# A change to a kernel

A Trainium2 kernel in raw Bass. Each change is traced through the code before it is run; then its result is given, and at the end why.

## The inputs

From the reference program:

~~~python
D_MODEL = 1024
BATCH = 1
SEQ = 2048
DEPTH = 1
MIX_W = 256
N_BRANCH = 4
CONV_A = 3
SC_HEADS = 4
POOL_WINDOWS = (2, 4, 8, 16)
POOL_GROUPS = len(POOL_WINDOWS)
POOL_GC = MIX_W // POOL_GROUPS
S5_GROUP_CH = 16
S5_GROUPS = MIX_W // S5_GROUP_CH
S5_STATE = 64
S5_EIG_CLIP = -1e-4
LRU_HEADS = 4
LRU_HD = MIX_W // LRU_HEADS
LRU_CONV = 4
LRU_C = 8.0
COLS_A = 3 * MIX_W
COLS_B = MIX_W
COLS_C = MIX_W
COLS_D = 2 * MIX_W
IN_COLS = COLS_A + COLS_B + COLS_C + COLS_D
N_GROUPS = 4
EXP_PER_GROUP = 8
N_EXPERTS = N_GROUPS * EXP_PER_GROUP
TOP_K = 2
D_EXPERT = 512
MOE_BLOCK = 128
EPS = 1e-6
kernel_name = "hybrid_gated_conv_pool_s5_rglru_hmoe"
~~~

The reference program's inputs, by name, type and shape:

~~~text
x: float32 [1, 2048, 1024]
norm1_g: float32 [1, 1024]
w_in: float32 [1, 1024, 1792]
conv_a_w: float32 [1, 3, 256]
pool_w: float32 [1, 4, 64, 64]
pool_b: float32 [1, 4, 64]
pool_scale: float32 [1, 256]
s5_lambda_re: float32 [1, 16, 64]
s5_lambda_im: float32 [1, 16, 64]
s5_log_step: float32 [1, 16]
s5_b_re: float32 [1, 16, 64, 16]
s5_b_im: float32 [1, 16, 64, 16]
s5_c_re: float32 [1, 16, 16, 64]
s5_c_im: float32 [1, 16, 16, 64]
s5_d: float32 [1, 256]
s5_glu_w: float32 [1, 256, 256]
s5_glu_b: float32 [1, 256]
lru_conv_w: float32 [1, 4, 256]
lru_conv_b: float32 [1, 256]
lru_wa: float32 [1, 4, 64, 64]
lru_ba: float32 [1, 4, 64]
lru_wx: float32 [1, 4, 64, 64]
lru_bx: float32 [1, 4, 64]
lru_lambda: float32 [1, 256]
merge_gate_w: float32 [1, 1024, 4096]
merge_gate_b: float32 [1, 4096]
branch_w: float32 [1, 4, 256, 1024]
w_out: float32 [1, 1024, 1024]
norm2_g: float32 [1, 1024]
router_group_w: float32 [1, 1024, 4]
router_group_b: float32 [1, 4]
router_expert_w: float32 [1, 1024, 32]
router_expert_b: float32 [1, 32]
expert_w1: float32 [1, 32, 1024, 512]
expert_w3: float32 [1, 32, 1024, 512]
expert_w2: float32 [1, 32, 512, 1024]
final_norm_g: float32 [1024]
~~~

## The kernel

This version passes the check below. Parts that the changes do not touch are left out, as marked.

~~~python
import math
from contextlib import ExitStack
import concourse.bass as bass
from concourse import mybir
F32 = mybir.dt.float32
F32R = mybir.dt.float32r
I32 = mybir.dt.int32
U32 = mybir.dt.uint32
ALU = mybir.AluOpType
ACT = mybir.ActivationFunctionType
AX = mybir.AxisListType
ds = bass.ds
P = 128
T = 2048
D = 1024
KD = D // P
# ... lines 17 to 19 left out
NBR = 4
G, EPG = 4, 8
E = G * EPG
DE = 512
FE = DE // P
R = G + E
HB = P // 2
PARTS = 5
BOTH, HIGH, LOW = slice(0, P), slice(HB, HB + P), slice(HB + P, HB + 2 * P)
NSTEP = (T - P) // HB
NB = 94
# ... lines 31 to 34 left out
class Ring:
# ... lines 36 to 39 left out
    def bank(self, use):
# ... lines 41 to 43 left out
class Steps:
    def __init__(self, eng, sem, per=0):
        self.eng, self.sem, self.per, self.n, self.base = eng, sem, per, 0, 0
# ... lines 47 to 51 left out
    def settle(self):
        self.eng.wait_ge(self.sem, self.base + self.n)
# ... lines 54 to 76 left out
def mix_branches(nc, io, dram, held_sems):
    CT = 512
# ... lines 79 to 85 left out
    with ExitStack() as ctx:
        def sb(name, shape, dt=F32):
            return ctx.enter_context(nc.sbuf_tensor(name, shape, dt))
        def sem(name):
            held_sems.append(nc.alloc_semaphore(name))
            return held_sems[-1]
        ps = [ctx.enter_context(nc.psum_tensor(f"mixps{i}", [P, CT], F32)) for i in range(8)]
# ... lines 93 to 102 left out
        gr = Ring(sem("act_tile_full"), sem("act_tile_free"), ps[0:2], g_uses)
        br = Ring(sem("dve_tile_full"), sem("dve_tile_free"), ps[2:4], b_uses)
# ... lines 105 to 108 left out
        ident = sb("ident", [P, P])
# ... lines 110 to 133 left out
        xT = sb("xT", [P, KD, CT])
# ... lines 135 to 167 left out
        y_full, y_free, y_pre, y_sq, y_u, y_t, yg_full, glu_t = (sem("y_full"), sem("y_free"), sem("y_pre"), sem("y_sq"),
# ... lines 169 to 214 left out
        def _(sp):
# ... lines 216 to 219 left out
            def load_x(first):
                for t in range(TC):
                    sp.dma_start(xin[:, t], io["x"][0, ds(first + t * P, P), :]).then_inc(x_in[t], 16)
            def store_xT(first):
                sp.dma_start(dram["xT"][:, :, ds(first, CT)].rearrange("k p t -> p k t"), xT[:]).then_inc(xT_out, 16)
# ... lines 225 to 228 left out
            sp.dma_start(g1[:], io["norm1_g"][0].rearrange("(k p) -> p k", p=P), allow_slow_non_contiguous=True).then_inc(g1_in, 16)
            for dst, src in angle_params:
                sp.dma_start(dst, src, allow_slow_non_contiguous=True).then_inc(angle_in, 16)
            for i in range(len(FIRST_F)):
                load_win(i)
            for dst, src in params:
                sp.dma_start(dst, src, allow_slow_non_contiguous=True).then_inc(par_in, 16)
            sp.wait_ge(bd_zero, 1)
            for i, nm in enumerate(("pool_w", "lru_wa", "lru_wx")):
                for g in range(4):
                    q = 64 * (g % 2)
                    sp.dma_start(bd[q:q + 64, i, g // 2, q:q + 64], io[nm][0, g]).then_inc(bd_in, 16)
# ... lines 241 to 249 left out
            def trip(c, last):
# ... lines 251 to 270 left out
                for i, b in enumerate((1, 3, 0, 2)):
                    sp.wait_ge(ys_full, c8 + 2 * i + 2)
                    sp.sem_inc(passed, 1)
                    sp.dma_start(dram["ys"][b, :, :, ds(c * CT, CT)].rearrange("j p t -> p j t"), ys[:, b]).then_inc(ys_out[b], 16)
# ... lines 275 to 283 left out
        def _(pool):
            pool.memset(bd[:], 0.0).then_inc(bd_zero, 1)
            pool.memset(ident[:], 0.0).then_inc(idz, 1)
# ... lines 287 to 308 left out
        def _(act):
# ... lines 310 to 315 left out
            def scale_rows(c):
                act.wait_ge(rst_set, c + 1)
                for t in range(TC):
                    act.activation(xin[:, t], xin[:, t], ACT.Copy, scale=rst[:, t:t + 1]).then_inc(xh_full, 1)
            def copy_xT(c, base):
                act.wait_ge(xT_out, c * 16 + 16)
                for k in range(KD):
                    act.wait_ge(gr.full, base + k + 1)
                    act.activation(xT[:, k], gr.bank(("t", k))[:], ACT.Copy, scale=g1[:, k:k + 1]).then_inc(gr.free, 1)
            def evac_first(c):
                for f in FIRST_F:
                    act.wait_ge(gr.full, first_turn(c, f))
                    act.activation(DST[f], gr.bank(("f", f))[:], ACT.Copy).then_inc(gr.free, 1)
# ... lines 329 to 338 left out
            for i in range(2):
                for u in range(2):
                    act.activation(BT[i][:, u], ps[4 + i][:, u * P:(u + 1) * P], ACT.Copy).then_inc(pre_a, 1)
                    act.activation(CTr[i][:, u], ps[6 + i][:, u * P:(u + 1) * P], ACT.Copy,
                                   scale=(1.0 if i == 0 else -1.0)).then_inc(pre_a, 1)
            def trip(c, last):
                gb, c8 = held(act, c * GPER + PRE), held(act, c * 8)
                def evac(dst, f):
                    act.wait_ge(gr.full, gb + gr.turn(("f", f)))
                    act.activation(dst, gr.bank(("f", f))[:], ACT.Copy).then_inc(gr.free, 1)
                for n, f in enumerate(SLOT_F):
                    if f in (4, 5):
                        continue
                    if f in (12, 13):
                        act.wait_ge(gr.full, gb + gr.turn(("f", f)))
                        act.activation(lq[:, f - 12], gr.bank(("f", f))[:], ACT.Square).then_inc(lru_a, 1)
# ... lines 355 to 368 left out
                    if n == 5:
                        for j in range(2):
                            act.wait_ge(gl_u, c * 2 + j + 1)
                            act.activation(lq[:, j], lq[:, j], ACT.Tanh, scale=GELU_S).then_inc(gl_t, 1)
                    if n == 7:
                        for j in range(2):
                            act.wait_ge(lru_q, c * 2 + j + 1)
                            act.activation(lru[:, j, 3], lru[:, j, 3], ACT.Sqrt, scale=-0.25).then_inc(lru_m, 1)
# ... lines 377 to 385 left out
                for j in range(2):
                    act.wait_ge(y_u, c * 2 + j + 1)
                    act.activation(yq[:, j], yq[:, j], ACT.Tanh, scale=GELU_S).then_inc(y_t, 1)
# ... lines 389 to 402 left out
        def _(pe):
# ... lines 404 to 411 left out
            def turn_x(c, base):
                pe.wait_ge(xh_full, c * TC + TC)
                for k in range(KD):
                    pe.wait_ge(gr.free, base + k + 1)
                    for t in range(TC):
                        last = pe.transpose(gr.bank(("t", k))[:, t * P:(t + 1) * P], xin[:, t, k * P:(k + 1) * P], ident[:])
                    last.then_inc(gr.full, 1)
# ... lines 419 to 434 left out
            def trip(c, last_trip):
                gb, bb, sb_ = held(pe, c * GPER + PRE), held(pe, c * BPER), held(pe, c * NS)
                pe.wait_ge(gr.free, first_turn(c, 9) + 2)
                for n, f in enumerate(SLOT_F):
# ... lines 439 to 447 left out
                    if n == 3:
                        for j in range(2):
                            pe.wait_ge(xc_full, c * 2 + j + 1)
                            for i, nm in enumerate(("r", "i")):
                                pe.wait_ge(gr.free, gb + gr.turn((nm, j)))
                                pe.matmul(gr.bank((nm, j))[:], bd[:, 1 + i, j], xc[:, j], start=True, stop=True).then_inc(gr.full, 1)
                    if n == 7:
                        for j in range(2):
                            pe.wait_ge(pooled, c * 2 + j + 1)
                            pe.wait_ge(br.free, bb + br.turn(("pool", j)))
                            pe.matmul(br.bank(("pool", j))[:], bd[:, 0, j], ys[:, 1, j], start=True, stop=True).then_inc(br.full, 1)
                    if 2 <= n < NS + 2:
                        s = n - 2
                        u, q = s // 4, 32 * (s % 4)
                        if s % 4 == 0:
                            pe.wait_ge(y_free, c * 2 + u + 1)
# ... lines 464 to 481 left out
        def _(dve):
# ... lines 483 to 486 left out
            dve.sem_inc(y_free, 1)
# ... lines 488 to 535 left out
            dve.tensor_copy(tcos[:, :, 0:1], pt(CO).unsqueeze(2)).then_inc(unit_rot, 1)
            dve.tensor_copy(tsin[:, :, 0:1], pt(ST).unsqueeze(2)).then_inc(unit_rot, 1)
# ... lines 538 to 600 left out
            def trip(c, last):
# ... lines 602 to 684 left out
                def conv_a(j):
                    stood(2 + j)
                    dve.wait_ge(br.full, bb + br.turn(("f", 4 + j)))
                    dve.tensor_tensor(va[:, j, 2:2 + CT], br.bank(("f", 4 + j))[:], bgcg[:, 2 + j], ALU.mult).then_inc(br.free, 1)
# ... lines 689 to 698 left out
                def y_in(u):
                    dve.wait_ge(y_full, cs + 4 * u + 4)
                    dve.scalar_tensor_tensor(yg[:, u], su[:, u], vec[:, SD, u:u + 1], yps[:], ALU.mult, ALU.add).then_inc(y_free, 1)
                    dve.wait_ge(y_free, c2 + u + 2)
# ... lines 703 to 743 left out
            with dve.Fori(0, CH - 1) as c:
                trip(c, False)
            trip(CH - 1, True)
def merge_branches(nc, io, dram, logits, done_sems):
    TM = 512
    TRIPS = T // TM
# ... lines 750 to 755 left out
    PIECE = 4
    PIECES = (KD + 2 * NBR) // PIECE
    SU = NBR
    assert PIECES == MT == 4
    with ExitStack() as ctx:
        def sb(name, shape, dt=F32):
            return ctx.enter_context(nc.sbuf_tensor(name, shape, dt))
        def sem(name):
            return ctx.enter_context(nc.semaphore(name))
        ps = [ctx.enter_context(nc.psum_tensor(f"mrgps{i}", [P, 512], F32)) for i in range(5)]
        act_hi, act_lo = sb("act_hi", [P, KD + 2 * NBR, TM], F32R), sb("act_lo", [P, KD + 2 * NBR, TM], F32R)
        act_raw = sb("act_raw", [P, 2, PIECE * TM])
        merged = sb("merged", [P, KD, TM])
        wout = sb("wout", [P, KD, D])
        w_raw = sb("w_raw", [P, NBR, WK, P])
        w_hi, w_lo = sb("w_hi", [P, 2, WK, P], F32R), sb("w_lo", [P, 2, WK, P], F32R)
        gt, tmp = sb("gt", [P, TM]), sb("tmp", [P, TM])
        xr, xn = sb("xr", [P, 2, D]), sb("xn", [P, 2, D])
        xnT = sb("xnT", [P, KD, P])
        sqj = sb("sqj", [P, D])
        g2 = sb("g2", [P, D])
        rw = sb("rw", [P, KD, R])
        rb = sb("rb", [P, R])
# ... lines 779 to 784 stand in the diff
        r_full, r_free = sem("router_full"), sem("router_free")
        par_in, idz, idn = sem("m_params_in"), sem("m_ident_zero"), sem("m_ident")
        w_in, w_hi_set, w_split = [sem(f"mw_in{k}") for k in range(NBR)], sem("w_hi_set"), sem("w_split")
        act_in, act_hi_set, act_split = [sem(f"acts_in{i}") for i in range(2)], sem("act_hi_set"), sem("act_split")
        wout_in = sem("wout_in")
        x_in, h_out, n_out = ([sem(f"{n}{i}") for i in range(2)] for n in ("xr_in", "h_out", "n_out"))
        h_done, sq_done, n_full = sem("h_done"), sem("h_squared"), sem("xn_full")
        half_b, dstep, passed = sem("half_bias"), sem("m_dve_step"), sem("m_passed")
        nc.clear_and_free_semaphores(done_sems)
        block = ctx.enter_context(nc.Block())
        params = ((mb[:], io["merge_gate_b"][0].rearrange("(k d p) -> p k d", k=NBR, p=P)),
                  (g2[:], io["norm2_g"][0:1].partition_broadcast(P)),
                  (rw[:, :, 0:G], io["router_group_w"][0].rearrange("(k p) n -> p k n", p=P)),
                  (rw[:, :, G:R], io["router_expert_w"][0].rearrange("(k p) n -> p k n", p=P)),
                  (rb[:, 0:G], io["router_group_b"][0:1].partition_broadcast(P)),
                  (rb[:, G:R], io["router_expert_b"][0:1].partition_broadcast(P)))
        @block.sync
        def _(sp):
            def load_piece(m, c):
                cols = ds(m * TM, TM)
                if c < PIECES // 2:
                    src = dram["xT"][PIECE * c:PIECE * (c + 1), :, cols].rearrange("k p t -> p k t")
                else:
                    b = 2 * (c - PIECES // 2)
                    src = dram["ys"][b:b + 2, :, :, cols].rearrange("b j p t -> p (b j) t")
                sp.dma_start(act_raw[:, c % 2].rearrange("p (k t) -> p k t", t=TM), src).then_inc(act_in[c % 2], 16)
            def load_weights(k, d):
                sp.dma_start(w_raw[:, k, 0:KD], io["merge_gate_w"][0, :, ds(k * D + d * P, P)].rearrange("(k p) n -> p k n", p=P))\
                  .then_inc(w_in[k], 16)
                sp.dma_start(w_raw[:, k, KD:WK], io["branch_w"][0, k, :, ds(d * P, P)].rearrange("(k p) n -> p k n", p=P))\
# ... lines 815 to 823 left out
            for dst, src in params:
                sp.dma_start(dst, src, allow_slow_non_contiguous=True).then_inc(par_in, 16)
            sp.dma_start(wout[:], io["w_out"][0].rearrange("(k p) n -> p k n", p=P)).then_inc(wout_in, 16)
# ... lines 827 to 829 left out
            with sp.Fori(0, TRIPS) as m:
                with sp.Fori(0, KD) as d:
                    for k in range(NBR):
                        sp.wait_ge(w_split, (m * KD + d) * SU + (k + 1))
                        load_weights(k, (d + 1) % KD)
                m8 = sp.snap(m * MT)
                def load_x(t):
                    sp.wait_ge(h_out[t % 2], 16 * (MT // 2) * m + 16 * (t // 2) + 16)
                    sp.dma_start(xr[:, t % 2], io["x"][0, ds(m * TM + t * P, P), :]).then_inc(x_in[t % 2], 16)
                load_x(0)
                load_x(1)
                for c in range(2):
                    sp.wait_ge(act_split, m * PIECES + (PIECES + c - 1))
                    load_piece((m + 1) % TRIPS, c)
                for t in range(MT):
                    if t + 2 < PIECES:
                        sp.wait_ge(act_split, m * PIECES + (PIECES + t + 1))
                        load_piece((m + 1) % TRIPS, t + 2)
                    sp.wait_ge(h_done, m8 + t + 1)
                    sp.dma_start(dram["h"][ds(m * TM + t * P, P), :], xr[:, t % 2]).then_inc(h_out[t % 2], 16)
                    sp.wait_ge(n_full, m8 + t + 1)
                    sp.dma_start(dram["xn"][ds(m * TM + t * P, P), :], xn[:, t % 2]).then_inc(n_out[t % 2], 16)
                    if t + 2 < MT:
                        load_x(t + 2)
            for i in range(2):
                sp.wait_ge(h_out[i], 16 + 16 * TRIPS * MT // 2)
                sp.wait_ge(n_out[i], 16 + 16 * TRIPS * MT // 2)
            for k in range(NBR):
                sp.wait_ge(w_in[k], 32 * (1 + TRIPS * KD))
        @block.gpsimd
        def _(pool):
            pool.memset(ident[:], 0.0).then_inc(idz, 1)
# ... lines 862 to 867 stand in the diff
            def piece_high(n, c):
                act.wait_ge(act_in[c % 2], n * 16)
                act.sem_inc(passed, 1)
                act.activation(act_hi[:, PIECE * c:PIECE * (c + 1)].rearrange("p k t -> p (k t)"), act_raw[:, c % 2],
                               ACT.Copy).then_inc(act_hi_set, 1)
            def weights_high(n, k):
                act.wait_ge(w_in[k], n * 32)
                act.sem_inc(passed, 1)
                act.activation(w_hi[:, k % 2].rearrange("p k n -> p (k n)"), w_raw[:, k].rearrange("p k n -> p (k n)"),
                               ACT.Copy).then_inc(w_hi_set, 1)
            piece_high(1, 0)
            weights_high(1, 0)
# ... lines 880 to 882 left out
            with act.Fori(0, TRIPS) as m:
                with act.Fori(0, KD) as d:
                    gb = act.snap(m * GPER + d * SU)
                    md = act.snap(m * KD + d)
                    for k in range(NBR):
# ... lines 888 to 891 left out
                        act.activation(gt[:], gbank[k % 2][:], ACT.Tanh, scale=0.5, bias=mb[:, k, ds(d, 1)]).then_inc(g_free, 1)
                gb = act.snap(m * GPER + KD * SU)
# ... lines 894 to 898 left out
                def turn(t):
                    act.wait_ge(r_full, m8 + t + 1)
                    for h in range(2):
                        act.wait_ge(g_full, gb + 2 * t + h + 1)
                        act.activation(xnT[:, 4 * h:4 * h + 4, :].rearrange("p k t -> p (k t)"), gbank[h][:],
                                       ACT.Copy).then_inc(g_free, 1)
# ... lines 905 to 913 left out
        def _(pe):
            pe.sem_inc(r_full, 1)
            pe.wait_ge(idn, 1)
            with pe.Fori(0, TRIPS) as m:
                with pe.Fori(0, KD) as d:
                    base = pe.snap(m * GPER + d * SU)
                    first = pe.snap((m * KD + d) * SU)
                    pieces = pe.snap(m * PIECES + 1)
                    def product(bank, k, w_tiles, a_tile):
                        for kk in w_tiles:
# ... lines 924 to 926 left out
                            for w, x in ((w_hi, act_hi), (w_hi, act_lo), (w_lo, act_hi)):
                                last = pe.matmul(bank[:], w[:, k % 2, kk], x[:, a], start=(kk == w_tiles[0] and x is act_hi and w is w_hi),
                                                 stop=(kk == w_tiles[-1] and w is w_lo))
                        return last
                    for k in range(NBR):
                        pe.wait_ge(w_split, first + k + 1)
                        pe.wait_ge(g_free, base + k + 1)
                        product(gbank[k % 2], k, range(KD), 0).then_inc(g_full, 1)
# ... lines 935 to 938 left out
                base = pe.snap(m * GPER + KD * SU)
# ... lines 940 to 947 left out
                def turn(t):
                    pe.wait_ge(n_full, m8 + t + 1)
                    for h in range(2):
                        pe.wait_ge(g_free, base + 2 * t + h + 1)
                        for kk in range(4):
                            last = pe.transpose(gbank[h][:, kk * P:(kk + 1) * P], xn[:, t % 2, (4 * h + kk) * P:(4 * h + kk + 1) * P], ident[:])
# ... lines 954 to 973 left out
        def _(dve):
# ... lines 975 to 977 left out
            def piece_low(n, c):
                dve.wait_ge(act_hi_set, n)
                hi = act_hi[:, PIECE * c:PIECE * (c + 1)].rearrange("p k t -> p (k t)")
                dve.tensor_tensor(act_lo[:, PIECE * c:PIECE * (c + 1)].rearrange("p k t -> p (k t)"), act_raw[:, c % 2],
                                  hi.bitcast(F32), ALU.subtract).then_inc(act_split, 1)
            def weights_low(n, k):
                dve.wait_ge(w_hi_set, n)
                hi, lo = (w[:, k % 2].rearrange("p k n -> p (k n)") for w in (w_hi, w_lo))
                dve.tensor_tensor(lo, w_raw[:, k].rearrange("p k n -> p (k n)"), hi.bitcast(F32), ALU.subtract).then_inc(w_split, 1)
# ... lines 987 to 993 left out
            with dve.Fori(0, TRIPS) as m:
# ... lines 995 to 1030 left out
                def logit(t):
                    dve.wait_ge(r_full, m8 + t + 2)
                    dve.tensor_tensor(logits[:, ds(m8 + t, 1), :].rearrange("p a r -> p (a r)"), rps[:, 0:R], rb[:], ALU.add).then_inc(r_free, 1)
# ... lines 1034 to 1046 left out
def route(nc, logits, table, pos, wts, ends, wt):
    with ExitStack() as ctx:
        def sb(name, shape, dt=F32):
            return ctx.enter_context(nc.sbuf_tensor(name, shape, dt))
        def sem(name):
            return ctx.enter_context(nc.semaphore(name))
# ... lines 1053 to 1078 left out
        def _(pool):
            kw = dict(allow_small_or_imprecise_dtypes=True)
            pool.iota(io_g[:], [[1, G]], base=0, channel_multiplier=0, **kw).then_inc(consts, 1)
            pool.iota(io_e[:], [[1, E]], base=0, channel_multiplier=0, **kw).then_inc(consts, 1)
# ... lines 1083 to 1085 left out
            pool.iota(io_over[:], [[HB, NSTEP]], base=P, channel_multiplier=0, **kw).then_inc(consts, 1)
# ... lines 1087 to 1120 left out
        def _(dve):
            s = Steps(dve, step)
            TTc = dve.tensor_tensor
            bc = lambda ap, n: ap.unsqueeze(2).to_broadcast([P, TT, n])
            row = lambda ap, n: ap.unsqueeze(1).to_broadcast([P, TT, n])
# ... lines 1126 to 1140 left out
            for g in range(G):
                s.mark(TTc(em[:, :, EPG * g:EPG * (g + 1)], lgE[:, :, EPG * g:EPG * (g + 1)],
                           gd[:, :, g:g + 1].to_broadcast([P, TT, EPG]), ALU.add))
            s.settle()
            s.link(dve.tensor_reduce(m1[:], em[:], AX.X, ALU.max))
            first_hot(oh[0][:], em[:], m1[:], io_e[:], E, eq[:], ei[:, :, 0])
# ... lines 1147 to 1149 left out
            first_hot(oh[1][:], em[:], m2[:], io_e[:], E, eq[:], ei[:, :, 1])
# ... lines 1151 to 1163 left out
            s.link(TTc(big[:], cnt[:].unsqueeze(2).to_broadcast([P, E, NSTEP]), io_over[:].unsqueeze(1).to_broadcast([P, E, NSTEP]), ALU.is_gt))
# ... lines 1165 to 1168 left out
            s.mark(dve.memset(ends[:, 0:1], 0))
            s.mark(dve.tensor_copy(ends[:, 1:E + 1], nbi[:]))
            s.link(dve.tensor_scalar(nbe[:], nbi[:], -1.0, float(RANKS), ALU.add, ALU.mult))
            s.link(TTc(off[:].rearrange("p t e -> p (t e)"), rank_ps[:], cum[:].rearrange("p t e -> p (t e)"), ALU.add))
            s.link(TTc(off[:], off[:], row(nbe[:], E), ALU.add))
# ... lines 1174 to 1178 left out
            s.mark(dve.tensor_scalar(posq[:], pos[:], HB.bit_length() - 1, RANKS // HB - 1, ALU.logical_shift_right, ALU.bitwise_and))
# ... lines 1180 to 1186 left out
            s.link(dve.scalar_tensor_tensor(slotf[:], backm[:], -float(HB), slotf[:], ALU.mult, ALU.add))
            s.link(TTc(ei[:], ei[:], blkf[:], ALU.add))
            s.link(dve.scalar_tensor_tensor(posf[:], ei[:], float(HB), slotf[:], ALU.mult, ALU.add))
# ... lines 1190 to 1195 left out
            dve.wait_ge(tab_ready, 1)
            s.link(dve.tensor_copy(table[:], tab_ps[:, 0:NBT]))
class ExpertWeights:
    def __init__(self, ctx, nc, io):
        def sb(name, shape, dt):
            return ctx.enter_context(nc.sbuf_tensor(name, shape, dt))
        def sem(name):
            return ctx.enter_context(nc.semaphore(name))
        self.io = io
        self.raw13, self.hi13, self.lo13 = (sb(f"w13_{n}", [P, 4, KD * P * 2], dt) for n, dt in (("raw", F32), ("hi", F32R), ("lo", F32R)))
        self.raw2, self.hi2, self.lo2 = (sb(f"w2_{n}", [P, FE, D], dt) for n, dt in (("raw", F32), ("hi", F32R), ("lo", F32R)))
        self.in13, self.in2 = [sem(f"w13_in{i}") for i in range(4)], sem("w2_in")
# ... lines 1208 to 1216 stand in the diff
        act.wait_ge(self.in13[i], e * 16 + 16)
        act.activation(self.hi13[:, i], self.raw13[:, i], ACT.Copy).then_inc(self.high13, 1)
    def write_high2(self, act, e):
        act.wait_ge(self.in2, e * 16 + 16)
        for f in range(FE):
            act.activation(self.hi2[:, f], self.raw2[:, f], ACT.Copy).then_inc(self.high2, 1)
    def write_low13(self, eng, e, i):
        eng.wait_ge(self.high13, e * 4 + (i + 1))
        eng.tensor_tensor(self.lo13[:, i], self.raw13[:, i], self.hi13[:, i].bitcast(F32), ALU.subtract).then_inc(self.split13, 1)
    def write_low2(self, eng, e):
        for f in range(FE):
            eng.wait_ge(self.high2, e * 4 + (f + 1))
            eng.tensor_tensor(self.lo2[:, f], self.raw2[:, f], self.hi2[:, f].bitcast(F32), ALU.subtract).then_inc(self.split2, 1)
def run_experts(nc, dram, table, ends, wt):
    HC = 256
    with ExitStack() as ctx:
        def sb(name, shape, dt=F32):
            return ctx.enter_context(nc.sbuf_tensor(name, shape, dt))
# ... lines 1235 to 1251 stand in the diff
        h_turned, h_high, h_split = sem("h_turned"), sem("h_high"), sem("h_split")
        y_ps, y_free, y_out = sem("y_psum"), sem("y_read"), [sem(f"y_out{i}") for i in range(2)]
        high_set, sum_set, y_high_set, x_both = sem("h_high_set"), sem("h_sum_set"), sem("y_high_set"), sem("x_both")
        passed = sem("x_passed")
        block = ctx.enter_context(nc.Block())
        def over_blocks(eng, half_block, block_of):
            def expert(e, split):
                b0 = eng.value_load(ends[0:1, ds(e, 1)], min_val=0, max_val=NB - 1)
                b1 = eng.value_load(ends[0:1, ds(e + 1, 1)], min_val=1, max_val=NB - 1)
                last = eng.snap(b1 - 1)
                with eng.If(b0 < last):
                    with eng.Fori(b0, last) as g:
                        half_block(g, e)
                block_of(last, e, split)
            with eng.Fori(0, E - 1) as e:
                expert(e, True)
# ... lines 1268 to 1289 stand in the diff
                pool.wait_ge(turned, g * 2 + 2)
                pool.sem_inc(passed, 1)
                pool.tensor_copy(idx[:], table[:, ds(g, 1)]).then_inc(idx_set, 1)
                pool.wait_ge(idx_set, g + 1)
                pool.sem_inc(passed, 1)
                pool.indirect_dma_start(xg[:], None, dram["xn"], bass.IndirectOffsetOnAxis(idx[:], 0)).then_inc(gathered, 16)
            def half_block(g, e):
                gather(g + 2)
            def one(g, e, split):
                gather(g + 2)
                if split:
                    wt.write_low2(pool, pool.snap(e + 1))
            gather(0)
            pool.memset(ident[:], 0.0).then_inc(idz, 1)
# ... lines 1304 to 1310 stand in the diff
            pool.wait_ge(gathered, total * 16 + 32)
            pool.sem_inc(passed, 1)
        @block.tensor
        def _(pe):
            def turn_x(g, h):
                if h == 0:
                    pe.wait_ge(gathered, g * 16 + 16)
                for k in range(4):
                    last = pe.transpose(tbank[h][:, k * P:(k + 1) * P], xg[:, (4 * h + k) * P:(4 * h + k + 1) * P], ident[:])
                last.then_inc(turned, 1)
# ... lines 1321 to 1376 stand in the diff
            turn_x(0, 0)
            turn_x(0, 1)
            with pe.Fori(0, E) as e:
                b0 = pe.value_load(ends[0:1, ds(e, 1)], min_val=0, max_val=NB - 1)
                b1 = pe.value_load(ends[0:1, ds(e + 1, 1)], min_val=1, max_val=NB - 1)
                e4 = pe.snap(e * 4)
                final = pe.snap(b1 - 1)
                with pe.If(b0 < final):
                    with pe.Fori(b0, final) as g:
                        half_block(g, e4)
                one(final, e4)
        @block.scalar
        def _(act):
            act.sem_inc(y_free, 3)
            act.sem_inc(tanh_d, 1)
            act.sem_inc(h_high, 1)
            for n in range(2):
                act.sem_inc(y_out[n], 16)
# ... lines 1395 to 1422 stand in the diff
                for n in range(2):
                    act.wait_ge(y_free, g * 2 + (n + 4))
# ... lines 1425 to 1436 stand in the diff
                high_x(g + 1, 1)
                high_h(g, 1, P)
                if nxt is not None:
                    for i in range(2, 4):
                        wt.write_high13(act, nxt, i)
                for n in range(2):
                    act.wait_ge(y_ps, g * 2 + (n + 2))
                    act.wait_ge(y_out[n], g * 16 + 16)
                    act.activation(ysb[:, n], ybank[n][:], ACT.Copy, scale=0.5).then_inc(y_free, 1)
                    act.wait_ge(y_free, g * 2 + (n + 4))
                    act.dma_start(dram["y"][ds(act.snap(g + e) * HB, P), n * 512:(n + 1) * 512], ysb[:, n]).then_inc(y_out[n], 16)
                if nxt is not None:
                    wt.write_high2(act, nxt)
            high_x(0, 0)
            high_x(0, 1)
            over_blocks(act, half_block, one)
            total = act.value_load(ends[0:1, E:E + 1], min_val=1, max_val=NB - 1)
            for n in range(2):
                act.wait_ge(y_out[n], total * 16 + 16)
            act.sem_inc(passed, 1)
        @block.vector
        def _(dve):
            dve.memset(hg[:], 0.0).then_inc(gated, 1)
# ... lines 1460 to 1484 stand in the diff
                turned_x = tbank[h][:].rearrange("p (k t) -> p k t", t=P)
                hi, lo, lo_half = (xT[:, 4 * h:4 * h + 4, part] for part in (HIGH, LOW, slice(0, HB)))
# ... lines 1487 to 1509 stand in the diff
                low_h(g, 1, P)
                if nxt is not None:
                    for i in range(1, 4):
                        wt.write_low13(dve, nxt, i)
            low_x(0, 0)
            low_x(0, 1)
            over_blocks(dve, half_block, one)
def combine(nc, io, dram, pos, wts, out):
    with ExitStack() as ctx:
        def sb(name, shape, dt=F32):
            return ctx.enter_context(nc.sbuf_tensor(name, shape, dt))
        def sem(name):
            return ctx.enter_context(nc.semaphore(name))
        B, Q = 8, 2
        y = [sb(f"cy{k}", [P, B, D]) for k in range(2)]
        h = sb("ch", [P, B, D])
        o = sb("co", [P, B, D])
        sqj = sb("csq", [P, 2, D])
        fg = sb("fg", [P, D])
# ... lines 1529 to 1536 left out
        def _(sp):
            def load_h(i):
                sp.dma_start(h[:, i % B], dram["h"][i * P:(i + 1) * P, :]).then_inc(h_in[i % B // Q], 16)
            for i in range(B):
                load_h(i)
                if i == 1:
                    sp.dma_start(fg[:], io["final_norm_g"].rearrange("(a n) -> a n", a=1).partition_broadcast(P)).then_inc(fg_in, 16)
# ... lines 1544 to 1551 left out
        def _(pool):
# ... lines 1553 to 1555 left out
            for i in range(TT):
# ... lines 1557 to 1559 left out
                for k in range(2):
                    pool.indirect_dma_start(y[k][:, b], None, dram["y"], bass.IndirectOffsetOnAxis(idx[:, k, i:i + 1], 0)).then_inc(y_in[b], 16)
# ... lines 1562 to 1570 left out
        def _(dve):
# ... lines 1572 to 1579 left out
            def norms(q):
                first = q * Q
                four = slice(first % B, first % B + Q)
                dve.wait_ge(sq, first + Q)
                s.link(dve.tensor_scalar(msq[:, four], ssq[:, four], 1.0 / D, EPS, ALU.mult, ALU.add))
# ... lines 1585 to 1597 left out
def trunk(nc, io, out):
    dram = {
        "xT": nc.dram_tensor("xn1_feature_major", [KD, P, T], F32, kind="Internal").ap(),
        "ys": nc.dram_tensor("branches", [NBR, 2, P, T], F32, kind="Internal").ap(),
        "h": nc.dram_tensor("residual", [T, D], F32, kind="Internal").ap(),
        "xn": nc.dram_tensor("xn2", [T, D], F32, kind="Internal").ap(),
        "y": nc.dram_tensor("expert_rows", [(NB + E) * HB, D], F32, kind="Internal").ap(),
    }
    with ExitStack() as ctx:
# ... lines 1607 to 1609 left out
        ends = ctx.enter_context(nc.sbuf_tensor("ends", [P, E + 1], I32))
        mix_sems = []
        mix_branches(nc, io, dram, mix_sems)
        with nc.sbuf_tensor("logits", [P, TT, R], F32) as logits:
            merge_branches(nc, io, dram, logits, mix_sems)
            with ExitStack() as weights_ctx:
                wt = ExpertWeights(weights_ctx, nc, io)
# ... lines 1617 to 1623 left out
def kernel(**inputs):
# ... lines 1625 to 1629 left out
    arrays, io = {}, {}
    for name in _INS:
        a = _np.ascontiguousarray(inputs[name])
        arrays[f"in_{name}_dram"] = a
        io[name] = nc.dram_tensor(f"in_{name}_dram", a.shape, _mybir.dt.from_np(a.dtype), kind="ExternalInput").ap()
# ... lines 1635 to 1638 left out
~~~

## The check

Each version is built for the chip and then run in the instruction-level simulator with its race detector on. The run must end, and the outputs must be finite and agree with the reference within bounds. A version can fail by a data race, a semaphore race, a deadlock, NaN or inf, wrong values, a read of memory that it has not written, or a refusal by the build. The simulator fills memory that was never written with NaN and refuses most reads of bytes that still belong to an earlier tile.

## Change 1, to the kernel above

~~~diff
--- before.py
+++ after.py
@@ -779,6 +779,9 @@
         mb = sb("mb", [P, NBR, KD])
         ident = sb("m_ident", [P, P])
         ssq, msq, rst, rh, rt = (sb(f"m_st{i}", [P, 2]) for i in range(5))
+        FILL = (NB + E) * HB // (TRIPS * KD)
+        zeros = sb("zeros", [FILL // 2, 256])
+        zeros_set, zeros_out = sem("zeros_set"), sem("zeros_out")
         GPER = BPER = KD * SU + 2 * MT
         g_full, g_free, b_full, b_free = sem("gate_full"), sem("gate_free"), sem("prod_full"), sem("prod_free")
         gbank, bbank, rps = ps[0:2], ps[2:4], ps[4]
@@ -862,6 +865,13 @@
             pool.wait_ge(idz, 1)
             pool.affine_select(out=ident[:], in_=ident[:], compare_op=ALU.not_equal, fill=1.0, base=0,
                                pattern=[[-1, P]], channel_multiplier=1).then_inc(idn, 1)
+            pool.memset(zeros[:], 0.0).then_inc(zeros_set, 1)
+            pool.wait_ge(zeros_set, 1)
+            with pool.Fori(0, TRIPS * KD) as i:
+                pool.wait_ge(w_split, i * SU + 1)
+                pool.dma_start(dram["y"][ds(i * FILL, FILL), :].rearrange("(p r) (q n) -> p (r q) n", r=2, n=256),
+                               zeros[:].unsqueeze(1).to_broadcast([FILL // 2, 2 * D // 256, 256])).then_inc(zeros_out, 16)
+            pool.wait_ge(zeros_out, 16 * TRIPS * KD)
         @block.scalar
         def _(act):
             act.sem_inc(g_free, 2)
@@ -1208,9 +1218,9 @@
         self.last13, self.last2 = self.lo13, self.lo2
         self.high13, self.split13, self.high2, self.split2 = sem("w13_high"), sem("w13_split"), sem("w2_high"), sem("w2_split")
     def load13(self, eng, e, i):
-        j, name = i // 2, ("expert_w1", "expert_w3")[i % 2]
-        src = self.io[name][0, ds(e, 1), :, j * 256:(j + 1) * 256].rearrange("o (k p) n -> p (o k) n", p=P)
-        eng.dma_start(self.raw13[:, i].rearrange("p (k n) -> p k n", n=256), src).then_inc(self.in13[i], 16)
+        name, q = ("expert_w1", "expert_w3")[i // 2], KD * P // 2 * (i % 2)
+        src = self.io[name][0, ds(e, 1), q:q + KD * P // 2, :].rearrange("o (k p) n -> p (o k) n", p=P)
+        eng.dma_start(self.raw13[:, i].rearrange("p (k n) -> p k n", n=DE), src).then_inc(self.in13[i], 16)
     def load2(self, eng, e):
         eng.dma_start(self.raw2[:], self.io["expert_w2"][0, ds(e, 1)].rearrange("o (k p) n -> p (o k) n", p=P)).then_inc(self.in2, 16)
     def write_high13(self, act, e, i):
@@ -1235,17 +1245,16 @@
         def sem(name):
             return ctx.enter_context(nc.semaphore(name))
         ps = [ctx.enter_context(nc.psum_tensor(f"exps{i}", [P, 512], F32)) for i in range(8)]
-        tbank, hbank, gbank, ybank = ps[0:2], ps[2:4], ps[4:6], ps[6:8]
+        tbank, gate_ps, up_ps, tail_ps, ybank = ps[0:2], ps[2], ps[3:5], ps[5], ps[6:8]
+        hbank = (tail_ps, gate_ps)
         xg = sb("xg", [P, D])
         xT = sb("xT_parts", [P, KD, PARTS * HB], F32R)
         idx = sb("idx", [P, 1], I32)
-        th, gg, hg = sb("th", [P, 2, HC]), sb("gg", [P, 2, HC]), sb("hg", [P, 2, HC])
+        th, gg, hg = sb("th", [P, DE]), sb("gg", [P, DE]), sb("hg", [P, 2, HC])
         hT = sb("hT_parts", [P, FE, PARTS * HB], F32R)
-        hrow, hs, yrow = (sb(n, [HB, 2, 512]) for n in ("h_high_rows", "h_sums", "y_high_rows"))
+        hrow, yrow = (sb(n, [HB, 2, 512]) for n in ("h_high_rows", "y_high_rows"))
         ysb = sb("ysb", [P, 2, 512])
         ident = sb("x_ident", [P, P])
-        zeros = sb("zeros", [HB, D])
-        zeros_set, zeros_out = sem("zeros_set"), sem("zeros_out")
         idz, idn = sem("x_ident_zero"), sem("x_ident_set")
         idx_set, gathered, turned, x_high, x_split = sem("idx_set"), sem("gathered"), sem("x_turned"), sem("x_high"), sem("x_split")
         h_ps, tanh_d, gate_d, gated = sem("h_psum"), sem("h_tanh"), sem("h_gate"), sem("h_gated")
@@ -1268,22 +1277,12 @@
             expert(E - 1, False)
         @block.sync
         def _(sp):
-            total = sp.value_load(ends[0:1, E:E + 1], min_val=1, max_val=NB - 1)
-            def fill(n):
-                with sp.If(total + n < NB):
-                    sp.dma_start(dram["y"][ds((n * -1 + (NB + E - 1)) * HB, HB), :], zeros[:]).then_inc(zeros_out, 16)
-            sp.wait_ge(zeros_set, 1)
             with sp.Fori(0, E - 1) as e:
                 for i in range(4):
                     sp.wait_ge(wt.split13, e * 4 + (i + 1))
                     wt.load13(sp, e + 1, i)
                 sp.wait_ge(wt.split2, e * 4 + 4)
                 wt.load2(sp, e + 1)
-                fill(e * 2)
-                fill(e * 2 + 1)
-            with sp.Fori(0, total) as g:
-                sp.sem_inc(zeros_out, 16)
-            sp.wait_ge(zeros_out, NB * 16)
         @block.gpsimd
         def _(pool):
             def gather(g):
@@ -1304,7 +1303,6 @@
             pool.wait_ge(idz, 1)
             pool.affine_select(out=ident[:], in_=ident[:], compare_op=ALU.not_equal, fill=1.0, base=0,
                                pattern=[[-1, P]], channel_multiplier=1).then_inc(idn, 1)
-            pool.memset(zeros[:], 0.0).then_inc(zeros_set, 1)
             gather(1)
             over_blocks(pool, half_block, one)
             total = pool.value_load(ends[0:1, E:E + 1], min_val=1, max_val=NB - 1)
@@ -1321,56 +1319,52 @@
             def turn_h(g, j):
                 pe.wait_ge(gated, g * 2 + (j + 4))
                 for c in range(2):
-                    last = pe.transpose(gbank[j][:, c * P:(c + 1) * P], hg[:, j, c * P:(c + 1) * P], ident[:])
+                    last = pe.transpose(hbank[j][:, c * P:(c + 1) * P], hg[:, j, c * P:(c + 1) * P], ident[:])
                 last.then_inc(h_turned, 1)
-            def expand(g, e4, products):
+            def expand(bank, w, cols, e4, products):
+                for k in range(KD):
+                    if k % 4 == 0:
+                        pe.wait_ge(wt.split13, e4 + (2 * w + k // 4 + 1))
+                    part = slice(k % 4 * DE + cols.start, k % 4 * DE + cols.stop)
+                    for n, (x, weights) in enumerate(products(xT, k, wt.hi13, wt.lo13)):
+                        last = pe.matmul(bank[:, 0:cols.stop - cols.start], x, weights[:, 2 * w + k // 4, part],
+                                         start=(k + n == 0), stop=(k == KD - 1 and weights is wt.last13))
+                last.then_inc(h_ps, 1)
+            def contract(g, f, products):
+                if f % 2 == 0:
+                    pe.wait_ge(h_split, g * 2 + (f // 2 + 2))
+                for c in range(2):
+                    if f == 0:
+                        pe.wait_ge(y_free, g * 2 + (c + 2))
+                    for n, (x, weights) in enumerate(products(hT, f, wt.hi2, wt.lo2)):
+                        last = pe.matmul(ybank[c][:], x, weights[:, f, c * 512:(c + 1) * 512],
+                                         start=(f + n == 0), stop=(f == FE - 1 and weights is wt.last2))
+                    if f == FE - 1:
+                        last.then_inc(y_ps, 1)
+            def products_of(g, e4, products):
+                expand(gate_ps, 0, slice(0, DE), e4, products)
                 for j in range(2):
-                    pe.wait_ge(gated, g * 2 + (j + 2))
-                    for w in range(2):
-                        pe.wait_ge(wt.split13, e4 + (2 * j + w + 1))
-                        for k in range(KD):
-                            cols = slice(k * HC, (k + 1) * HC)
-                            for n, (x, weights) in enumerate(products(xT, k, wt.hi13, wt.lo13)):
-                                last = pe.matmul(hbank[j][:, w * HC:(w + 1) * HC], x, weights[:, 2 * j + w, cols],
-                                                 start=(k + n == 0), stop=(k == KD - 1 and weights is wt.last13))
-                    last.then_inc(h_ps, 1)
-            def contract(g, j, products):
-                pe.wait_ge(h_split, g * 2 + (j + 2))
-                for f in (2 * j, 2 * j + 1):
-                    for c in range(2):
-                        if f == 0:
-                            pe.wait_ge(y_free, g * 2 + (c + 2))
-                        for n, (x, weights) in enumerate(products(hT, f, wt.hi2, wt.lo2)):
-                            last = pe.matmul(ybank[c][:], x, weights[:, f, c * 512:(c + 1) * 512],
-                                             start=(f + n == 0), stop=(f == FE - 1 and weights is wt.last2))
-                        if f == FE - 1:
-                            last.then_inc(y_ps, 1)
+                    expand(up_ps[j], 1, slice(j * HC, (j + 1) * HC), e4, products)
+                turn_h(g, 0)
+                turn_x(g + 1, 0)
+                turn_x(g + 1, 1)
+                pe.wait_ge(wt.split2, e4 + 4)
+                contract(g, 0, products)
+                turn_h(g, 1)
+                for f in range(1, FE):
+                    contract(g, f, products)
             def block_products(parts, k, hi, lo):
                 return (parts[:, k, HIGH], hi), (parts[:, k, LOW], hi), (parts[:, k, HIGH], lo)
             def half_products(parts, k, hi, lo):
                 return (parts[:, k, BOTH], hi), (parts[:, k, BOTH], lo)
             def half_block(g, e4):
                 pe.wait_ge(x_both, g * 2 + 2)
-                expand(g, e4, half_products)
-                turn_h(g, 0)
-                turn_x(g + 1, 0)
-                pe.wait_ge(wt.split2, e4 + 4)
-                contract(g, 0, half_products)
-                turn_h(g, 1)
-                turn_x(g + 1, 1)
-                contract(g, 1, half_products)
+                products_of(g, e4, half_products)
             def one(g, e4):
                 pe.wait_ge(x_split, g * 2 + 2)
-                expand(g, e4, block_products)
-                turn_h(g, 0)
-                turn_x(g + 1, 0)
-                turn_x(g + 1, 1)
-                turn_h(g, 1)
-                pe.wait_ge(wt.split2, e4 + 4)
-                contract(g, 0, block_products)
-                contract(g, 1, block_products)
+                products_of(g, e4, block_products)
             pe.sem_inc(turned, 2)
-            pe.sem_inc(h_ps, 1)
+            pe.sem_inc(h_ps, 2)
             pe.sem_inc(h_turned, 1)
             pe.sem_inc(y_ps, 1)
             pe.wait_ge(idn, 1)
@@ -1395,28 +1389,29 @@
             def high_x(g, h):
                 act.wait_ge(turned, g * 2 + (h + 3))
                 act.activation(xT[:, 4 * h:4 * h + 4, HIGH], tbank[h][:].rearrange("p (k t) -> p k t", t=P), ACT.Copy).then_inc(x_high, 1)
-            def tanh(g, j):
-                act.wait_ge(h_ps, g * 2 + (j + 2))
-                act.activation(th[:, j], hbank[j][:, 0:HC], ACT.Tanh, scale=0.5).then_inc(tanh_d, 1)
+            def tanh(g):
+                act.wait_ge(h_ps, g * 3 + 3)
+                act.activation(th[:], gate_ps[:], ACT.Tanh, scale=0.5).then_inc(tanh_d, 1)
+            def half_tanh(g):
+                act.wait_ge(h_ps, g * 3 + 3)
+                act.activation(hrow[:, 0], gate_ps[HB:P, :], ACT.Copy).then_inc(high_set, 1)
+                act.wait_ge(sum_set, g * 3 + 1)
+                act.activation(th[0:HB], gate_ps[0:HB, :], ACT.Tanh, scale=0.5).then_inc(tanh_d, 1)
             def high_rows(g, j):
-                act.wait_ge(h_ps, g * 2 + (j + 2))
-                act.activation(hrow[:, j], hbank[j][HB:P, :], ACT.Copy).then_inc(high_set, 1)
-            def half_tanh(g, j):
-                act.wait_ge(sum_set, g * 2 + (j + 1))
-                act.activation(th[0:HB, j], hs[:, j, 0:HC], ACT.Tanh, scale=0.5).then_inc(tanh_d, 1)
+                act.wait_ge(h_ps, g * 3 + (j + 4))
+                act.activation(hrow[:, 1, j * HC:(j + 1) * HC], up_ps[j][HB:P, 0:HC], ACT.Copy).then_inc(high_set, 1)
             def high_h(g, j, n):
                 act.wait_ge(h_turned, g * 2 + (j + 2))
-                act.activation(hT[:, 2 * j:2 * j + 2, HIGH][:, :, 0:n], gbank[j][:, 0:HC].rearrange("p (f t) -> p f t", t=P)[:, :, 0:n],
+                act.activation(hT[:, 2 * j:2 * j + 2, HIGH][:, :, 0:n], hbank[j][:, 0:HC].rearrange("p (f t) -> p f t", t=P)[:, :, 0:n],
                                ACT.Copy).then_inc(h_high, 1)
             def half_block(g, e):
+                half_tanh(g)
                 high_rows(g, 0)
-                half_tanh(g, 0)
                 high_rows(g, 1)
                 high_h(g, 0, HB)
-                half_tanh(g, 1)
                 high_x(g + 1, 0)
+                high_x(g + 1, 1)
                 high_h(g, 1, HB)
-                high_x(g + 1, 1)
                 for n in range(2):
                     act.wait_ge(y_ps, g * 2 + (n + 2))
                     act.activation(yrow[:, n], ybank[n][HB:P, :], ACT.Copy, scale=0.5).then_inc(y_high_set, 1)
@@ -1425,12 +1420,11 @@
                     act.dma_start(dram["y"][ds(act.snap(g + e) * HB, HB), n * 512:(n + 1) * 512], ysb[0:HB, n]).then_inc(y_out[n], 16)
             def one(g, e, split):
                 nxt = act.snap(e + 1) if split else None
-                tanh(g, 0)
+                tanh(g)
                 if nxt is not None:
                     for i in range(2):
                         wt.write_high13(act, nxt, i)
-                tanh(g, 1)
-                act.sem_inc(high_set, 2)
+                act.sem_inc(high_set, 3)
                 act.sem_inc(y_high_set, 2)
                 high_h(g, 0, P)
                 high_x(g + 1, 0)
@@ -1460,25 +1454,31 @@
             dve.wait_ge(gated, 1)
             dve.sem_inc(gated, 2)
             dve.sem_inc(h_split, 1)
-            dve.sem_inc(gate_d, 1)
-            def gate(g, j):
-                dve.wait_ge(tanh_d, g * 2 + (j + 2))
-                dve.scalar_tensor_tensor(gg[:, j], th[:, j], 1.0, hbank[j][:, 0:HC], ALU.add, ALU.mult).then_inc(gate_d, 1)
-                dve.wait_ge(gate_d, g * 2 + (j + 2))
-                dve.tensor_tensor(hg[:, j], gg[:, j], hbank[j][:, HC:2 * HC], ALU.mult).then_inc(gated, 1)
-            def half_gate(g, j):
-                dve.wait_ge(high_set, g * 2 + (j + 1))
-                dve.tensor_tensor(hs[:, j], hbank[j][0:HB, :], hrow[:, j], ALU.add).then_inc(sum_set, 1)
-                dve.wait_ge(tanh_d, g * 2 + (j + 2))
-                dve.wait_ge(sum_set, g * 2 + (j + 1))
-                dve.scalar_tensor_tensor(gg[0:HB, j], th[0:HB, j], 1.0, hs[:, j, 0:HC], ALU.add, ALU.mult).then_inc(gate_d, 1)
-                dve.wait_ge(gate_d, g * 2 + (j + 2))
-                dve.tensor_tensor(hg[0:HB, j], gg[0:HB, j], hs[:, j, HC:2 * HC], ALU.mult).then_inc(gated, 1)
+            def gate(g):
+                dve.wait_ge(tanh_d, g + 1)
+                dve.scalar_tensor_tensor(gg[:], th[:], 1.0, gate_ps[:], ALU.add, ALU.mult).then_inc(gate_d, 1)
+            def gate_up(g, j):
+                dve.wait_ge(gate_d, g + 1)
+                dve.wait_ge(h_ps, g * 3 + (j + 4))
+                dve.tensor_tensor(hg[:, j], gg[:, j * HC:(j + 1) * HC], up_ps[j][:, 0:HC], ALU.mult).then_inc(gated, 1)
+            def half_gate(g):
+                dve.wait_ge(high_set, g * 3 + 1)
+                dve.tensor_tensor(gate_ps[0:HB, :], gate_ps[0:HB, :], hrow[:, 0], ALU.add).then_inc(sum_set, 1)
+                dve.wait_ge(tanh_d, g + 1)
+                dve.wait_ge(sum_set, g * 3 + 1)
+                dve.scalar_tensor_tensor(gg[0:HB], th[0:HB], 1.0, gate_ps[0:HB, :], ALU.add, ALU.mult).then_inc(gate_d, 1)
+            def half_gate_up(g, j):
+                cols = slice(j * HC, (j + 1) * HC)
+                dve.wait_ge(high_set, g * 3 + (j + 2))
+                dve.tensor_tensor(up_ps[j][0:HB, 0:HC], up_ps[j][0:HB, 0:HC], hrow[:, 1, cols], ALU.add).then_inc(sum_set, 1)
+                dve.wait_ge(gate_d, g + 1)
+                dve.wait_ge(sum_set, g * 3 + (j + 2))
+                dve.tensor_tensor(hg[0:HB, j], gg[0:HB, cols], up_ps[j][0:HB, 0:HC], ALU.mult).then_inc(gated, 1)
             def low_h(g, j, n):
                 dve.wait_ge(h_high, g * 2 + (j + 2))
                 hi = hT[:, 2 * j:2 * j + 2, HIGH][:, :, 0:n]
                 lo = hT[:, 2 * j:2 * j + 2, LOW if n == P else slice(0, HB)]
-                dve.tensor_tensor(lo, gbank[j][:, 0:HC].rearrange("p (f t) -> p f t", t=P)[:, :, 0:n], hi.bitcast(F32),
+                dve.tensor_tensor(lo, hbank[j][:, 0:HC].rearrange("p (f t) -> p f t", t=P)[:, :, 0:n], hi.bitcast(F32),
                                   ALU.subtract).then_inc(h_split, 1)
             def low_x(g, h):
                 dve.wait_ge(x_high, g * 2 + (h + 1))
@@ -1487,23 +1487,25 @@
                 dve.tensor_tensor(lo_half, turned_x[:, :, 0:HB], hi[:, :, 0:HB].bitcast(F32), ALU.subtract).then_inc(x_both, 1)
                 dve.tensor_tensor(lo, turned_x, hi.bitcast(F32), ALU.subtract).then_inc(x_split, 1)
             def half_block(g, e):
-                half_gate(g, 0)
-                half_gate(g, 1)
+                half_gate(g)
+                half_gate_up(g, 0)
+                half_gate_up(g, 1)
                 low_h(g, 0, HB)
                 low_x(g + 1, 0)
+                low_x(g + 1, 1)
                 low_h(g, 1, HB)
-                low_x(g + 1, 1)
                 for n in range(2):
                     dve.wait_ge(y_high_set, g * 2 + (n + 1))
                     dve.wait_ge(y_out[n], g * 16 + 16)
                     dve.scalar_tensor_tensor(ysb[0:HB, n], ybank[n][0:HB, :], 0.5, yrow[:, n], ALU.mult, ALU.add).then_inc(y_free, 1)
             def one(g, e, split):
                 nxt = dve.snap(e + 1) if split else None
-                gate(g, 0)
+                gate(g)
                 if nxt is not None:
                     wt.write_low13(dve, nxt, 0)
-                gate(g, 1)
-                dve.sem_inc(sum_set, 2)
+                gate_up(g, 0)
+                gate_up(g, 1)
+                dve.sem_inc(sum_set, 3)
                 low_h(g, 0, P)
                 low_x(g + 1, 0)
                 low_x(g + 1, 1)
~~~

### Trace

1. The diff, in order.
   - merge_branches: adds `zeros` [FILL//2, 256], `zeros_set` and `zeros_out`. Its Pool block now fills `dram["y"]`.
   - load13: the four slices become row halves of w1, then of w3.
   - run_experts banks: `gate_ps`=ps2, `up_ps`=ps3,4, `tail_ps`=ps5, `hbank`=(ps5, ps2). `th` and `gg` become [P, DE]; `hs` and the old `zeros` go.
   - SP and Pool in run_experts: the fill is removed.
   - PE: expand, contract and the order of turns are new; `h_ps` starts at 2.
   - ACT: one `tanh` per block, `half_tanh`, `high_rows`; `high_set` +3.
   - DVE: gate, gate_up and the half forms; the `gate_d` start is removed; `sum_set` +3.

2. Zero fill. FILL = 126*64 // 32 = 252, and 252*32 = 8064, all rows. Trip 0 writes rows 0..251, trip 16 rows 4032..4283, trip 31 rows 7812..8063. The destination `"(p r) (q n) -> p (r q) n"` is [126, 8, 256], and the broadcast source is [126, 8, 256]. The memset covers all 126 partitions, and `pool.wait_ge(zeros_set, 1)` orders it before the DMAs. `w_split` is waited to 31*4+1 = 125, while SP in the same block waits to 128, so it is reached. The final wait, 512 = 32*16, counts every DMA in full, so the later expert stores cannot meet a pending zero.

3. SBUF space in merge. act_hi/lo 65536, act_raw 16384, merged 16384, wout 32768, w_raw 20480 and w_hi/lo 20480 (WK taken as 10), gt/tmp 4096, xr/xn 16384, xnT+sqj+g2 12288, rw/rb/mb/ident about 1936, statistics 40, zeros 1024: about 207800. Logits 2304 and ends 132 give about 210236, plus unseen table, pos and wts tiles. The Trainium skill gives about 208 KiB = 212992. Roughly 2.7 KB remains for those tiles; their shapes are left out, so nothing printed shows an overflow.

4. Weight layout. Slice i has 2048 elements = 4 row tiles of 512. For k=5, w=1, PE reads slice 2+1=3, columns 512..1023, which hold w3 rows 640..767. These match `xT[:, 5]`. Waits on `split13` are e4+1, +2, +3, +4. Rewriting slices 0 and 1 follows `tanh(g)`, whose `h_ps` wait 3g+3 means the gate matmuls are finished; slices 2 and 3 follow high_h(g,1), later than both up products. This closes.

5. PE banks. Does expand(gate) of g+1 overwrite ps2 while it is read? `contract(g, 2)` waits `h_split` 2g+3, which low_h(g,1) gives after h_high 2g+3. Both readers are done. turn_h(g,1) into ps2 waits `gated` 2g+5, behind gate. ps5 is released by `h_split` 2g+2. The up banks are released by `gated` 2g+4 and 2g+5. These waits cover the removed one, provided gate itself is ordered.

6. Progress. PE runs turn_h 0, turn_x 0, turn_x 1, contract 0, turn_h 1; ACT runs high_h 0, high_x 0, high_x 1, high_h 1; DVE uses the same order. Pool's gather(g+2) needs turned 2g+6, from turn_x(g+1,1). `split2` at e4+4 comes from Pool's write in the preceding expert. No cycle appears.

7. Semaphore starts. `h_ps` starts at 2: gate gives 3g+3, up gives 3g+4 and 3g+5, as waited. `gate_d` starts at 0, gate gives g+1, as waited. `high_set` and `sum_set` start at 0, three per block, as waited. `tanh_d` remains: the scalar block still prints `act.sem_inc(tanh_d, 1)`, in the lines between the hunks ending at old line 1376 and starting at 1395. No hunk removes it.

8. Is `dve.wait_ge(tanh_d, g + 1)` then met by the right increment? One tanh per block makes the value g+2 after tanh(g). At g=0 the wait is for 1, which the opening sem_inc already supplies; tanh(0) gives 2. At g=10 the wait is for 11, supplied by tanh(9); tanh(10) gives 12. At any last g the wait is again one increment early. The old wait, g*2+(j+2), had allowed for the start of 1.

9. Does another wait cover the missing order? In half_gate(0), DVE passes `high_set` 1, writes the sum into ps2[0:64], and raises `sum_set` to 1. It then passes `tanh_d` >= 1 at once and `sum_set` >= 1, and reads `th[0:HB]` and `gate_ps[0:HB]`. ACT waits on that same `sum_set` >= 1 and then writes `th[0:HB]` while reading `gate_ps[0:HB]`. Nothing orders the read and write of `th`; both engines also touch ps2 in the same quadrants, which the Trainium skill's PSUM page names a collision, reads against reads included.

10. In `one`, gate(g) has only the `tanh_d` wait. For a first block taken as `one`, DVE can read `th` and ps2 while PE still runs the gate matmuls into ps2. In later blocks it may use the previous block's `th`. The `h_ps` wait in gate_up comes after the read in gate, so it protects nothing there.

11. In-place sums. `gate_ps[0:HB]` has one PSUM input beside `hrow`, both starting at partition 0, with a 4-byte output: legal. `hrow` is rewritten only after the next `h_ps`, which lies behind `gated`.

12. Weighing. The fill, layout and bank moves close on printed lines. The off-by-one on `tanh_d` does not, and it holds in every block on any schedule. Its first effect is an unordered DVE read of `th` against ACT's write, with a PSUM bank overlap. An unwritten `th` at g=0, NaN or wrong values are possible faces of the same fault, but the race detector is expected to report the unordered accesses first. Forecast: a data race in run_experts.

Verdict before the run: it fails with a data race (chance of passing: 3 in 100).

### Result

The version read memory that it had not written, or went out of bounds.

~~~text
RuntimeError: Attempt to read data for sbuf tensor th (id: 138) accessed memory that's potentially conflicting with
  - cum (line 1060, 
~~~

## Trying a fix

Steps 7 to 10 hold the fault: `act.sem_inc(tanh_d, 1)` survives, so the DVE passes `tanh_d` >= 1 and reads `th` before any tanh. The bytes then date from `cum` (line 1060). The message is cut after that. Removing that start mends both waits, `gate` and `half_gate`.

~~~diff
--- before.py
+++ after.py
@@ -1383,5 +1383,4 @@
         def _(act):
             act.sem_inc(y_free, 3)
-            act.sem_inc(tanh_d, 1)
             act.sem_inc(h_high, 1)
             for n in range(2):
~~~

With `tanh_d` starting at 0, `tanh(g)` or `half_tanh(g)` raises it to g+1, which both DVE waits ask for. Neither ACT function waits on the DVE's gate product, so no cycle arises. The starts of `h_ps`, `gate_d`, `high_set` and `sum_set` already match their waits. What remains is a fault hidden behind this one in the new bank order or the moved zero fill; the printed waits make that unlikely. Chance of passing: 88 in 100.

The patched version passed the check.

The run confirms that the opening increment was the fault: without it both gate waits pass only after their block's tanh, and the version passes (it was not run on a chip). The patch cures the fault, adds no wait, and gives up no part of the change. The other place would be the two `tanh_d` waits, raised to `g + 2`. It was not tried.

## Why change 1 failed

The rule is in the code: a count that a semaphore is given at the start has to be added to every wait that is to pass only after a later raise. In the passing kernel the waits were `g * 2 + (j + 2)`, which allowed for the start of 1; `g + 1` does not.

A chip would be harmed (not run): by the code the wait passes one block early, so DVE may take old `th`. The PSUM page also reports errors when two engines touch one bank and quadrant together.

The trace in hindsight. Steps 7 to 9 reached the cause, and their counts recount correctly. The false step is 12: "An unwritten `th` at g=0, NaN or wrong values are possible faces of the same fault, but the race detector is expected to report the unordered accesses first." That order was assumed.

Step 10 saw that `gate(0)` has only the `tanh_d` wait, but called the early read something DVE "can" do and did not carry it to `th`'s first write. If block 0 runs as `one`, ACT's first write of `th` sits behind `h_ps` 3 and the gate matmuls, while DVE's read after `low_x(0, 1)` has nothing left to wait for. On that path the read meets bytes that no one has written under that name. The stated rule of the check, which refuses a read of bytes that still belong to an earlier tile, favoured the memory refusal over the data race. Which form block 0 took is not shown.

Step 12 is right that the off-by-one holds in every block. Its error is the report it forecast: the early read was real, but the run gave the memory refusal and not a data race. The patched version passed with only the opening increment removed, so no second fault showed.

To carry over. When a change alters how often a semaphore is raised per block, recount its opening `sem_inc` against the new wait, even where that line stands outside the diff. If the wait is one early at the first trip, check whether the guarded tile has been written at all before calling it a race.
